# A change to a kernel

A Trainium2 kernel in Tile for eight cores. Each change is traced through the code before it is run; then its result is given, and at the end why.

## The inputs

From the reference program:

~~~python
D_MODEL = 1024
BATCH = 1
SEQ = 512
DEPTH = 2
N_MIXERS = 2
N_NSA_LAYERS = (DEPTH + N_MIXERS - 1) // N_MIXERS
N_DIFF_LAYERS = DEPTH // N_MIXERS
REL_BUCKETS = 32
REL_MAX_DIST = 128
N_BIAS_MAPS = 16
NSA_HEADS = 16
NSA_GROUPS = 4
NSA_HPG = NSA_HEADS // NSA_GROUPS
NSA_HEAD_DIM = D_MODEL // NSA_HEADS
NSA_WIDTH = NSA_HEADS * NSA_HEAD_DIM
NSA_KV = NSA_GROUPS * NSA_HEAD_DIM
CMP_BLOCK = 32
CMP_STRIDE = 16
CMP_HIDDEN = 2 * NSA_HEAD_DIM
SEL_BLOCK = 64
SEL_TOPK = 8
WINDOW = 512
NSA_QBLOCK = 64
NSA_SPLIT_SIZES = [NSA_WIDTH] + [NSA_KV] * 6 + [3 * NSA_HEADS, NSA_WIDTH]
NSA_IN = sum(NSA_SPLIT_SIZES)
DIFF_HEADS = 8
DIFF_HALF = D_MODEL // (2 * DIFF_HEADS)
DIFF_VDIM = 2 * DIFF_HALF
DIFF_WIDTH = DIFF_HEADS * DIFF_VDIM
DIFF_IN = 4 * DIFF_WIDTH
DIFF_QBLOCK = 128
NEG = -1e30
BIG = 1e9
EPS = 1e-6
kernel_name = "hybrid_nsa_diffattn_sandwich"
_drawn_inputs = setup_float32
def setup_float32(seed: int = 0) -> dict:
    key = jax.random.key(0)
    ks = jax.random.split(key, 20)
    nrm = jax.random.normal
    f32 = jnp.float32
    A, Bn = N_NSA_LAYERS, N_DIFF_LAYERS
    ld = CMP_BLOCK * NSA_HEAD_DIM
    return {
        "x": nrm(ks[0], (BATCH, SEQ, D_MODEL), f32),
        "rel_bias_table": 0.3 * nrm(ks[1], (REL_BUCKETS, N_BIAS_MAPS), f32),
        "norm_pre": 1.0 + 0.05 * nrm(ks[2], (DEPTH, D_MODEL), f32),
        "norm_post": 1.0 + 0.05 * nrm(ks[3], (DEPTH, D_MODEL), f32),
        "nsa_w_in": nrm(ks[4], (A, D_MODEL, NSA_IN), f32) * D_MODEL ** -0.5,
        "nsa_cmp_pe_k": 0.5 * nrm(ks[5], (A, CMP_BLOCK, NSA_HEAD_DIM), f32),
        "nsa_cmp_w1_k": nrm(ks[6], (A, ld, CMP_HIDDEN), f32) * ld ** -0.5,
        "nsa_cmp_w2_k": nrm(ks[7], (A, CMP_HIDDEN, NSA_HEAD_DIM), f32) * CMP_HIDDEN ** -0.5,
        "nsa_cmp_pe_v": 0.5 * nrm(ks[8], (A, CMP_BLOCK, NSA_HEAD_DIM), f32),
        "nsa_cmp_w1_v": nrm(ks[9], (A, ld, CMP_HIDDEN), f32) * ld ** -0.5,
        "nsa_cmp_w2_v": nrm(ks[10], (A, CMP_HIDDEN, NSA_HEAD_DIM), f32) * CMP_HIDDEN ** -0.5,
        "nsa_w_out": nrm(ks[11], (A, NSA_WIDTH, D_MODEL), f32) * NSA_WIDTH ** -0.5,
        "diff_w_in": nrm(ks[12], (Bn, D_MODEL, DIFF_IN), f32) * D_MODEL ** -0.5,
        "diff_lambda_q1": 0.1 * nrm(ks[13], (Bn, DIFF_HALF), f32),
        "diff_lambda_k1": 0.1 * nrm(ks[14], (Bn, DIFF_HALF), f32),
        "diff_lambda_q2": 0.1 * nrm(ks[15], (Bn, DIFF_HALF), f32),
        "diff_lambda_k2": 0.1 * nrm(ks[16], (Bn, DIFF_HALF), f32),
        "diff_subln": 1.0 + 0.05 * nrm(ks[17], (Bn, DIFF_WIDTH), f32),
        "diff_w_out": nrm(ks[18], (Bn, DIFF_WIDTH, D_MODEL), f32) * DIFF_WIDTH ** -0.5,
    }
def setup_float32(seed=0):
    import zlib
    import numpy as np
    out = dict(_drawn_inputs(seed))
    spreads = {}
    factors = {'diff_lambda_k1': 2.86, 'diff_lambda_k2': 3.076}
    for name, (base, spread) in spreads.items():
        noise = np.random.default_rng([zlib.crc32(name.encode()), seed]).standard_normal(out[name].shape)
        drawn = base * np.exp(spread * noise) if base else spread * noise
        out[name] = __import__('jax').numpy.asarray(drawn.astype(out[name].dtype))
    for name, factor in factors.items():
        out[name] = (out[name] * factor).astype(out[name].dtype)
    return out
def setup_inputs():
    return {k: jnp.asarray(v).astype(jnp.bfloat16) for k, v in setup_float32(0).items()}
~~~

## The kernel

This version passes the check below.

~~~python
import math
import numpy as np
import ml_dtypes
from concourse import mybir
import concourse.bass as bass
BF = mybir.dt.bfloat16
F32 = mybir.dt.float32
AF = mybir.ActivationFunctionType
OP = mybir.AluOpType
AX = mybir.AxisListType
RG = [list(range(8))]
MESH = ("core_a", "core_b", "hbm")
EPS = 1e-6
NEG = -1e30
LAMBDA_INIT = 0.8 - 0.6 * math.exp(-0.3)
NJ = 1040
J0 = 32
WX = 872
XNEAR = 225
def input_shard_spec():
    return {"rel_bias_table": (None, MESH)}
def _rel_bucket(n):
    n = np.maximum(n, 0)
    nf = np.maximum(n, 1).astype(np.float32)
    large = 16 + (np.log(nf / np.float32(16)) / np.float32(math.log(8.0)) * np.float32(16)).astype(np.int32)
    return np.where(n < 16, n, np.minimum(large, 31))
def _consts():
    dist = 512 - np.arange(NJ)
    onehot = np.zeros((33, NJ), np.float32)
    for j, d in enumerate(dist):
        onehot[32 if d < 0 else int(_rel_bucket(np.array(d))), j] = 1.0
    rev = np.zeros((128, 2, 128), np.float32)
    for p in range(128):
        for hh in range(2):
            rev[p, hh, 127 - (hh * 64 + p % 64)] = 1.0
    ident = np.eye(128, dtype=np.float32)
    m = np.arange(128)
    quad = (m[:, None] % 32 == m[None, :] % 32).astype(np.float32)
    blk = np.zeros((128, 4), np.float32)
    for p in range(128):
        if p % 32 != 31:
            blk[p, p // 32] = 1.0
    anyc = np.ones((128, 1), np.float32)
    anyc[:31, 0] = 0.0
    f = np.concatenate([quad, blk, anyc], axis=1)
    b = np.concatenate([rev.reshape(128, 256), ident], axis=1).astype(ml_dtypes.bfloat16)
    return onehot.astype(ml_dtypes.bfloat16), b, f
def kernel(tc, ins, outs):
    nc = tc.nc
    V, A, G, PE = nc.vector, nc.scalar, nc.gpsimd, nc.tensor
    onehot_np, cb_np, cf_np = _consts()
    onehot_d = nc.inline_tensor(onehot_np, name="c_onehot")
    cb_d = nc.inline_tensor(cb_np, name="c_bf")
    cf_d = nc.inline_tensor(cf_np, name="c_f32")
    rv_d = nc.dram_tensor("rv_scratch", [2, NJ], BF)
    x = ins["x"][0]
    w_in = ins["nsa_w_in"][0].rearrange("(k p) c -> p k c", p=128)
    dw_in = ins["diff_w_in"][0].rearrange("(k p) c -> p k c", p=128)
    with tc.sbuf_pool(name="sb", bufs=1) as sb, \
         tc.psum_pool(name="p_s", bufs=4) as p_s, \
         tc.psum_pool(name="p_m", bufs=2) as p_m, \
         tc.psum_pool(name="p_o", bufs=2) as p_o:
        def T(shape, dt, name):
            return sb.tile(shape, dt, name=name)
        def MM(shape, name, dt=F32):
            return p_m.tile(shape, dt, name=name, tag="mm")
        def SS(shape, name, dt=F32):
            return p_s.tile(shape, dt, name=name, tag="ss")
        def OO(shape, name):
            return p_o.tile(shape, F32, name=name, tag="oo")
        warm = T([128, 512], BF, "warm")
        V.memset(warm[:], 0.0)
        ones = T([128, 128], BF, "ones")
        V.memset(ones[:], 1.0)
        mhalf = T([128, 4], F32, "mhalf")
        V.memset(mhalf[:], -0.5)
        tab = T([33, 2], BF, "tab")
        V.memset(tab[32:33, :], NEG)
        Vn = T([128, 4, 2, 65], BF, "Vn")
        V.memset(Vn[:, :, :, 64:65], 1.0)
        V2 = T([128, 4, 129], BF, "V2")
        V.memset(V2[:, :, 128:129], 1.0)
        hs = T([128, 2, 32], F32, "hs")
        V.memset(hs[:], 0.0)
        Pc = T([128, 2, 4, 32], BF, "Pc")
        V.memset(Pc[:], 0.0)
        gp8 = T([8, 128], BF, "gp8")
        oneh = T([33, NJ], BF, "oneh")
        cb = T([128, 384], BF, "cb")
        cf = T([128, 133], F32, "cf")
        xn = T([128, 4, 1024], BF, "xn")
        W1 = T([128, 8, 646], BF, "W1")
        A.dma_start(out=cb[:], in_=cb_d[:, :])
        A.dma_start(out=gp8[:], in_=ins["norm_pre"][0].rearrange("(k p) -> k p", p=128))
        G.dma_start(out=tab[0:32, :], in_=ins["rel_bias_table"][:, :])
        G.dma_start(out=oneh[:], in_=onehot_d[:, :])
        for t in range(4):
            nc.sync.dma_start(out=xn[:, t, :], in_=x[128 * t:128 * t + 128, :])
        pid = nc.partition_id()
        grp = pid // 2
        w_kv = w_in[:, :, 1024:2560].rearrange("p k (s c) -> p k s c", s=6)
        def load_kv(dst, first, step):
            for i in range(2):
                nc.sync.dma_start(out=W1[:, :, dst + 64 * i:dst + 64 * i + 64], in_=w_kv[:, :, first + i * step, bass.ds(grp * 64, 64)])
        nc.sync.dma_start(out=W1[:, :, 0:128], in_=w_in[:, :, bass.ds(pid * 128, 128)])
        load_kv(256, 2, 2)
        load_kv(128, 0, 1)
        load_kv(384, 3, 2)
        nc.sync.dma_start(out=W1[:, :, 512:640], in_=w_in[:, :, bass.ds(pid * 128 + 2608, 128)])
        nc.sync.dma_start(out=W1[:, :, 640:646], in_=w_in[:, :, bass.ds(pid * 6 + 2560, 6)])
        rev = cb[:, 0:256].rearrange("p (a b) -> p a b", a=2)
        ident = cb[:, 256:384]
        quad = cf[:, 0:128]
        blk = cf[:, 128:132]
        anyc = cf[:, 132:133]
        C1 = T([128, 32, 128], BF, "C1")
        for i, s in enumerate("kv"):
            nc.sync.dma_start(out=C1[64 * i:64 * i + 64, :, :],
                              in_=ins["nsa_cmp_w1_" + s][0].rearrange("(j d) h -> d j h", d=64))
        WO = T([128, 8, 1024], BF, "WO")
        wo_r = ins["nsa_w_out"][0].rearrange("(k p) c -> p k c", p=128)
        for i in range(4):
            nc.sync.dma_start(out=WO[:, 2 * i:2 * i + 2, :], in_=wo_r[:, 2 * i:2 * i + 2, :])
        D1 = T([128, 8, 4, 128], BF, "D1")
        def load_d1(i):
            nc.sync.dma_start(out=D1[:, :, i, :], in_=dw_in[:, :, bass.ds(pid * 128 + 1024 * i, 128)])
        load_d1(0)
        load_d1(1)
        WO2 = T([128, 8, 1024], BF, "WO2")
        wo2_r = ins["diff_w_out"][0].rearrange("(k p) c -> p k c", p=128)
        def heat(n, tile, width):
            for _ in range(n):
                PE.matmul(tile[:, 0:width], lhsT=warm[:, 0:128], rhs=warm[:, 0:width], start=True, stop=True, skip_group_check=True)
        pb0 = MM([128, 512], "pb0")
        heat(7, pb0, 512)
        rv = T([2, NJ], BF, "rv")
        b31 = T([2, 1], F32, "b31")
        WT = T([128, 2, WX], BF, "WT")
        for i, (a, b) in enumerate(((0, 512), (512, 1024), (1024, NJ))):
            t = pb0 if i == 0 else MM([128, 512], "pbias")
            PE.matmul(t[0:2, 0:b - a], lhsT=tab[:, :], rhs=oneh[:, a:b], start=True, stop=True, skip_group_check=True)
            if i == 0:
                V.tensor_copy(b31[:], t[0:2, 0:1])
            V.tensor_scalar(rv[:, a:b], t[0:2, 0:b - a], b31[:, 0:1], None, op0=OP.subtract)
        G.dma_start(out=rv_d[:, :], in_=rv[:])
        for x0, x1_ in ((XNEAR, 640), (0, XNEAR), (640, WX)):
            for h in range(2):
                base = rv_d[h:h + 1, J0 + x0:J0 + x0 + 1]
                src = bass.AP(tensor=base.tensor, offset=base.offset, ap=[[1, 64], [64, 2], [1, x1_ - x0]])
                G.dma_start(out=WT[64 * h:64 * h + 64, :, x0:x1_], in_=src)
        G.dma_start(out=cf[:], in_=cf_d[:, :])
        pe = T([32, 128], BF, "pe")
        W2k = T([128, 2, 64], BF, "W2k")
        W2v = T([128, 64], BF, "W2v")
        for i, s in enumerate("kv"):
            G.dma_start(out=pe[:, 64 * i:64 * i + 64], in_=ins["nsa_cmp_pe_" + s][0])
        for i in range(2):
            G.dma_start(out=W2k[:, i, :], in_=ins["nsa_cmp_w2_k"][0])
        G.dma_start(out=W2v[:], in_=ins["nsa_cmp_w2_v"][0])
        xres = T([128, 2, 256], BF, "xres")
        gpost = T([128, 2, 256], BF, "gpost")
        gpre2 = T([128, 256], BF, "gpre2")
        for q in range(4):
            sl = slice(32 * q, 32 * q + 32)
            cs = slice(256 * q, 256 * q + 256)
            G.dma_start(out=xres[sl, :, :], in_=x.rearrange("(v t) c -> t v c", v=2)[bass.ds(pid * 32, 32), :, cs])
            G.dma_start(out=gpost[sl, :, :], in_=ins["norm_post"][:, cs].unsqueeze(0).to_broadcast([32, 2, 256]))
            G.dma_start(out=gpre2[sl, :], in_=ins["norm_pre"][1, cs].unsqueeze(0).to_broadcast([32, 256]))
        lamv = T([128, 4, 64], BF, "lamv")
        for i, n in enumerate(("q1", "k1", "q2", "k2")):
            G.dma_start(out=lamv[:, i, :], in_=ins["diff_lambda_" + n][0:1, :].to_broadcast([128, 64]))
        sub = T([128, 128], BF, "sub")
        G.dma_start(out=sub[:], in_=ins["diff_subln"][0:1, bass.ds(pid * 128, 128)].to_broadcast([128, 128]))
        def rsqrt_mean(src, width, name, n=1):
            v = T([128, n], F32, name + "_v")
            r = T([128, n], F32, name + "_r")
            V.tensor_scalar(v[:], src, 1.0 / width, EPS, op0=OP.mult, op1=OP.add)
            G.tensor_tensor(r[:], v[:], mhalf[:, 0:n], op=OP.pow)
            return r
        pgp = MM([128, 8], "pgp", BF)
        PE.transpose(pgp[:], gp8[:], ident[0:8, 0:8])
        gpf = T([128, 8], F32, "gpf")
        V.tensor_copy(gpf[:], pgp[:])
        xg = T([128, 8, 512], BF, "xg")
        xj = T([128, 1024], BF, "xj")
        sx = T([128, 4], F32, "sx")
        rn = T([128, 4], F32, "rn")
        rh = T([128, 4], F32, "rh")
        rq = T([128, 4], F32, "rq")
        rhi = T([128, 4], BF, "rhi")
        rlo = T([128, 4], F32, "rlo")
        dg = T([128, 2, 4, 128], BF, "dg")
        for v in range(2):
            tx = [SS([128, 4, 256], "tx", BF) for i in range(2)]
            for tt in range(2):
                t = 2 * v + tt
                A.activation(xj[:], xn[:, t, :], AF.Square, accum_out=sx[:, t:t + 1])
                for k in range(8):
                    PE.transpose(tx[k // 4][:, k % 4, 128 * tt:128 * tt + 128], xn[:, t, 128 * k:128 * k + 128], ident)
            for k in range(8):
                V.tensor_scalar(xg[:, k, 256 * v:256 * v + 256], tx[k // 4][:, k % 4, :], gpf[:, k:k + 1], None, op0=OP.mult)
            c = slice(2 * v, 2 * v + 2)
            r_ = rsqrt_mean(sx[:, c], 1024, "rn%d" % v, 2)
            V.tensor_copy(rn[:, c], r_[:])
            V.tensor_copy(rhi[:, c], r_[:])
            V.tensor_tensor(rlo[:, c], r_[:], rhi[:, c], op=OP.subtract)
            for t in range(2 * v, 2 * v + 2):
                V.tensor_scalar(dg[:, 0, t, :], ident, rn[:, t:t + 1], None, op0=OP.mult)
                A.activation(dg[:, 1, t, :], ident, AF.Copy, scale=rlo[:, t:t + 1])
        G.tensor_scalar(rh[:], rn[:], 0.5, None, op0=OP.mult)
        G.tensor_scalar(rq[:], rn[:], 0.25, None, op0=OP.mult)
        qT = T([128, 512], BF, "qT")
        KA = T([128, 512], BF, "KA")
        KB = T([128, 512], BF, "KB")
        kvc = T([128, 544], BF, "kvc")
        rb = T([128, 512], F32, "rb")
        def proj1(p_, c0):
            for k in range(8):
                PE.matmul(p_[:], lhsT=W1[:, k, c0:c0 + 128], rhs=xg[:, k, :], start=(k == 0), stop=(k == 7), skip_group_check=True)
        pq_ = MM([128, 512], "pq")
        heat(3, pq_, 512)
        proj1(pq_, 0)
        prb = SS([128, 512], "prb")
        for i in range(2):
            PE.matmul(prb[:], lhsT=ones[:], rhs=dg[:, i].rearrange("p a b -> p (a b)"), start=(i == 0), stop=(i == 1))
        A.activation(rb[:], prb[:], AF.Copy)
        pk_ = MM([128, 512], "pk")
        proj1(pk_, 256)
        V.scalar_tensor_tensor(qT[:], pq_[:], 0.125, rb[:], op0=OP.mult, op1=OP.mult)
        V.tensor_tensor(KA[:], pk_[:], rb[:], op=OP.mult)
        V.tensor_copy(KB[0:64, :], KA[64:128, :])
        A.activation(KB[64:128, :], KA[0:64, :], AF.Copy)
        pkv_ = MM([128, 512], "pkv")
        proj1(pkv_, 128)
        V.tensor_tensor(kvc[:, 0:512], pkv_[:], rb[:], op=OP.mult)
        def scores(q, kk, t, name):
            n = 128 * (t + 1)
            S = [SS([128, 512], "S") for h in range(2)]
            for h in range(2):
                PE.matmul(S[h][:, 0:n], lhsT=q[64 * h:64 * h + 64, 128 * t:128 * t + 128],
                          rhs=kk[h][64 * h:64 * h + 64, 0:n], start=True, stop=False)
            a = max(0, n - 256)
            x0 = XNEAR + (128 if t == 0 else 0)
            for hh in range(2):
                for h in range(2):
                    PE.matmul(S[h][:, a:n], lhsT=rev[64 * h:64 * h + 64, hh, :],
                              rhs=WT[64 * h:64 * h + 64, hh, x0:x0 + n - a], start=False, stop=(hh == 1))
            P = T([128, 2, n], BF, "P" + name)
            for h in range(2):
                nm = T([128, 1], F32, "nm%s%d" % (name, h))
                V.tensor_reduce(nm[:], S[h][:, 0:n], axis=AX.X, op=OP.max, negate=True)
                A.activation(P[:, h, :], S[h][:, 0:n], AF.Exp, bias=nm[:, 0:1])
            return P
        def ptrans(P, t, name):
            m = 2 * (t + 1)
            tp = MM([128, m, 128], "tp", BF)
            Pf = P[:].rearrange("p a b -> p (a b)")
            for i in range(m):
                PE.transpose(tp[:, i, :], Pf[:, 128 * i:128 * i + 128], ident)
            PT = T([128, m, 128], BF, "PT" + name)
            V.tensor_copy(PT[:], tp[:])
            return PT
        kks = {1: (KA, KB), 2: (KB, KA)}
        P1 = {}
        def scores1(b, t):
            P1[b, t] = scores(qT, kks[b], t, "a%d%d" % (b, t))
        tz = T([128, 4, 134], F32, "tz")
        zs = T([128, 4, 128], F32, "zs")
        gr = T([128, 4, 6], F32, "gr")
        def natural1(t):
            p_ = MM([128, 262], "pnat")
            for k in range(8):
                PE.matmul(p_[:], lhsT=xg[:, k, 128 * t:128 * t + 128], rhs=W1[:, k, 384:646], start=(k == 0), stop=(k == 7))
            A.activation(tz[:, t, :], p_[:, 128:262], AF.Tanh, scale=rh[:, t:t + 1])
            V.tensor_scalar(Vn[:, t, :, 0:64], p_[:, 0:128].rearrange("p (a b) -> p a b", a=2), rn[:, t:t + 1], None, op0=OP.mult)
            V.scalar_tensor_tensor(zs[:, t, :], tz[:, t, 0:128], 1.0, p_[:, 128:256], op0=OP.add, op1=OP.mult)
            V.tensor_scalar(gr[:, t, :], tz[:, t, 128:134], 1.0, rq[:, t:t + 1], op0=OP.add, op1=OP.mult)
        ob = T([128, 4, 2, 64], F32, "ob")
        og = T([128, 4, 128], BF, "og")
        def pv1(t):
            O = OO([128, 2, 2, 65], "O")
            for b in (1, 2):
                PT = ptrans(P1[b, t], t, "a%d%d" % (b, t))
                for h in range(2):
                    for kt in range(t + 1):
                        PE.matmul(O[:, b - 1, h, :], lhsT=PT[:, h * (t + 1) + kt, :], rhs=Vn[:, kt, b - 1, :],
                                  start=(kt == 0), stop=(kt == t), skip_group_check=True)
            co = T([128, 2, 2], F32, "co%d" % t)
            V.reciprocal(co[:], O[:, :, :, 64])
            V.tensor_tensor(co[:], co[:], gr[:, t, :].rearrange("p (h b) -> p b h", h=2)[:, 1:3, :], op=OP.mult)
            for h in range(2):
                A.activation(ob[:, t, h, :], O[:, 0, h, 0:64], AF.Copy, scale=co[:, 0, h:h + 1])
                V.scalar_tensor_tensor(ob[:, t, h, :], O[:, 1, h, 0:64], co[:, 1, h:h + 1], ob[:, t, h, :], op0=OP.mult, op1=OP.add)
        he = T([128, 2, 32], F32, "he")
        hb = T([128, 2, 32], BF, "hb")
        kcT = T([128, 32], BF, "kcT")
        hv4 = T([128, 4, 32], BF, "hv4")
        V4 = T([128, 4, 65], BF, "V4")
        cm = T([128, 2, 4], F32, "cm")
        cs_ = T([128, 2, 4, 31], F32, "cs_")
        PcT = T([128, 2, 128], BF, "PcT")
        def compress_a():
            ppe = MM([128, 32], "ppe", BF)
            PE.transpose(ppe[:, :], pe[:, :], ident[0:32, 0:32])
            V.tensor_copy(kvc[:, 512:544], ppe[:, :])
            ph = [SS([128, 33], "ph") for i in range(2)]
            for j in range(32):
                for i in range(2):
                    PE.matmul(ph[i][:], lhsT=C1[64 * i:64 * i + 64, j, :],
                              rhs=kvc[64 * i:64 * i + 64, j:j + 513:16], start=(j == 0), stop=(j == 31))
            for i in range(2):
                hpe = T([128, 1], F32, "hpe%d" % i)
                V.tensor_copy(hpe[:], ph[i][:, 32:33])
                V.tensor_scalar(hs[:, i, 0:31], ph[i][:, 0:31], hpe[:, 0:1], None, op0=OP.add)
            A.activation(he[:], hs[:], AF.Tanh, scale=0.5)
            V.scalar_tensor_tensor(hb[:], he[:], 1.0, hs[:], op0=OP.add, op1=OP.mult)
        def compress_b():
            pk = MM([128, 32], "pkc")
            PE.matmul(pk[:], lhsT=W2k[:].rearrange("p a b -> p (a b)"), rhs=hb[:, 0, :], start=True, stop=True)
            V.tensor_scalar(kcT[:], pk[:], 0.5, None, op0=OP.mult)
            V.tensor_scalar(hv4[:], hb[:, 1:2, :].to_broadcast([128, 4, 32]), 0.5, None, op0=OP.mult)
            pv = MM([128, 64], "pvc")
            PE.matmul(pv[:], lhsT=hv4[:].rearrange("p a b -> p (a b)"), rhs=W2v[:], start=True, stop=True)
            V.tensor_tensor(V4[:, :, 0:64], pv[:].unsqueeze(1).to_broadcast([128, 4, 64]),
                            blk.unsqueeze(2).to_broadcast([128, 4, 64]), op=OP.mult)
            V.tensor_copy(V4[:, :, 64], blk)
        def compress_c():
            Sc = [SS([128, 4, 32], "Sc") for h in range(2)]
            for t in range(4):
                for h in range(2):
                    PE.matmul(Sc[h][:, t, 0:31], lhsT=qT[64 * h:64 * h + 64, 128 * t:128 * t + 128],
                              rhs=kcT[64 * h:64 * h + 64, 0:31], start=True, stop=False, skip_group_check=True)
                for hh in range(2):
                    xc = 384 - 128 * t
                    for h in range(2):
                        PE.matmul(Sc[h][:, t, 0:31], lhsT=rev[64 * h:64 * h + 64, hh, :],
                                  rhs=WT[64 * h:64 * h + 64, hh, xc:xc + 481:16],
                                  start=False, stop=(hh == 1), skip_group_check=True)
            for h in range(2):
                V.tensor_reduce(cm[:, h, :], Sc[h][:, :, 0:31], axis=AX.X, op=OP.max)
                V.tensor_tensor(cs_[:, h], Sc[h][:, :, 0:31], cm[:, h, :].unsqueeze(2).to_broadcast([128, 4, 31]), op=OP.subtract)
            A.activation(Pc[:, :, :, 0:31], cs_[:], AF.Exp)
        def compress_d():
            ptc = MM([128, 2, 128], "ptc", BF)
            for h in range(2):
                PE.transpose(ptc[:, h, :], Pc[:, h].rearrange("p a b -> p (a b)"), ident)
            V.tensor_copy(PcT[:], ptc[:])
        def pvc(v):
            O = OO([128, 2, 2, 65], "Oc")
            for tt in range(2):
                for h in range(2):
                    PE.matmul(O[:, tt, h, :], lhsT=PcT[:, h, :], rhs=V4[:, 2 * v + tt, :], start=True, stop=True, skip_group_check=True)
            co = T([128, 2, 2], F32, "cc%d" % v)
            V.reciprocal(co[:], O[:, :, :, 64])
            V.tensor_tensor(co[:], co[:], gr[:, 2 * v:2 * v + 2, :].rearrange("p t (h b) -> p t h b", h=2)[:, :, :, 0], op=OP.mult)
            if v == 0:
                V.tensor_scalar(co[:, 0, :], co[:, 0, :], anyc, None, op0=OP.mult)
            for tt in range(2):
                t = 2 * v + tt
                for h in range(2):
                    V.scalar_tensor_tensor(ob[:, t, h, :], O[:, tt, h, 0:64], co[:, tt, h:h + 1], ob[:, t, h, :], op0=OP.mult, op1=OP.add)
            V.tensor_tensor(og[:, 2 * v:2 * v + 2, :], ob[:, 2 * v:2 * v + 2].rearrange("p t a b -> p t (a b)"), zs[:, 2 * v:2 * v + 2, :], op=OP.mult)
        def send_heads(src, hv, name):
            pt = MM([128, 2, 128], name + "_pt", BF)
            for i in range(2):
                PE.transpose(pt[:, i, :], src[:, 2 * hv + i, :], ident)
            oT = T([128, 8, 32], BF, name + "_oT")
            V.tensor_copy(oT[:].rearrange("p s f -> p (s f)"), pt[:].rearrange("p a b -> p (a b)"))
            oA = T([128, 8, 32], BF, name + "_oA")
            with tc.collective(replica_groups=RG, shared_outs=[oA[:]], sems=1, stream=name) as cc:
                (recv,) = cc.sems
                inc = cc.remote_dma_broadcast_einops(oA[:], oT[:], remote_sem=recv, rearrange="R p S f -> S p R f")
                cc.wait_inc(recv, inc, acquire=[oA[:]])
            return oA
        def allgather(dst, src, pat, name):
            with tc.collective(replica_groups=RG, shared_outs=[dst[:]], sems=1, stream=name) as cc:
                (recv,) = cc.sems
                inc = cc.remote_dma_broadcast_einops(dst[:], src[:], remote_sem=recv, repeat=pat)
                cc.wait_inc(recv, inc, acquire=[dst[:]])
        def row_rstd(src, name):
            pr = MM([128, 1], name + "_p")
            PE.matmul(pr[:], lhsT=quad, rhs=src, start=True, stop=True)
            return rsqrt_mean(pr[:], 1024, name)
        def out_proj(oA, wo, layer, name, hot=0):
            y = MM([128, 256], name + "_y")
            heat(hot, y, 256)
            for r in range(8):
                for q in range(4):
                    PE.matmul(y[32 * q:32 * q + 32, :], lhsT=oA[:, r, :], rhs=wo[:, r, 256 * q:256 * q + 256],
                              start=(r == 0), stop=(r == 7), skip_group_check=True, tile_position=(0, 32 * q))
            junk = T([128, 256], BF, name + "_junk")
            ss = T([128, 1], F32, name + "_ss")
            A.activation(junk[:], y[:], AF.Square, accum_out=ss[:])
            gy = T([128, 256], F32, name + "_gy")
            V.tensor_tensor(gy[:], y[:], gpost[:, layer, :], op=OP.mult)
            return gy, ss
        def add_norm(gy, ss, resid, odt, name):
            r1 = row_rstd(ss[:], name + "_n")
            res = T([128, 256], odt, name + "_res")
            V.scalar_tensor_tensor(res[:], gy[:], r1[:, 0:1], resid, op0=OP.mult, op1=OP.add)
            return res
        x1 = {}
        U = {}
        u2 = {}
        ss2 = {}
        def bound_a(hv, gy, ss):
            x1[hv] = add_norm(gy, ss, xres[:, hv, :], F32, "o1%d" % hv)
            junk2 = T([128, 256], BF, "junk2%d" % hv)
            ss2[hv] = T([128, 1], F32, "ss2%d" % hv)
            A.activation(junk2[:], x1[hv][:], AF.Square, accum_out=ss2[hv][:])
        def bound_b(hv):
            r2 = row_rstd(ss2[hv][:], "n2%d" % hv)
            u2[hv] = T([128, 2, 128], BF, "u2%d" % hv)
            V.scalar_tensor_tensor(u2[hv][:].rearrange("p a b -> p (a b)"), x1[hv][:], r2[:, 0:1], gpre2[:], op0=OP.mult, op1=OP.mult)
        def bound_c(hv):
            pt = MM([128, 2, 128], "pu2", BF)
            for j in range(2):
                PE.transpose(pt[:, j, :], u2[hv][:, j, :], ident)
            u2T = T([128, 8, 32], BF, "u2T%d" % hv)
            V.tensor_copy(u2T[:].rearrange("p (q j) t -> p j q t", q=4), pt[:].rearrange("p j (q t) -> p j q t", q=4))
            U[hv] = T([128, 8, 8, 32], BF, "U%d" % hv)
            allgather(U[hv], u2T, "R p k f -> S p k R f", "ag%d" % hv)
        q2 = T([128, 512], BF, "q2")
        k2 = T([128, 512], BF, "k2")
        tz2 = T([128, 4, 128], F32, "tz2")
        z2 = T([128, 4, 128], F32, "z2")
        subh = T([128, 128], F32, "subh")
        def proj2(hv, i):
            u, dst = U[hv], (q2, k2)[i]
            p_ = MM([128, 256], "pproj2")
            for k in range(8):
                PE.matmul(p_[:], lhsT=D1[:, k, i, :], rhs=u[:, k, :, :].rearrange("p a b -> p (a b)"), start=(k == 0), stop=(k == 7))
            A.activation(dst[:, 256 * hv:256 * hv + 256], p_[:], AF.Copy, scale=0.125 if i == 0 else 1.0)
        def natural2(t):
            u, tt = U[t // 2], t % 2
            p_ = MM([128, 256], "pnat2")
            for k in range(8):
                PE.matmul(p_[:], lhsT=u[:, k, 4 * tt:4 * tt + 4, :].rearrange("p a b -> p (a b)"), rhs=D1[:, k, 2:4, :], start=(k == 0), stop=(k == 7))
            A.activation(tz2[:, t, :], p_[:, 128:256], AF.Tanh, scale=0.5)
            V.tensor_copy(V2[:, t, 0:128], p_[:, 0:128])
            V.scalar_tensor_tensor(z2[:, t, :], tz2[:, t, :], 1.0, p_[:, 128:256], op0=OP.add, op1=OP.mult)
            G.tensor_tensor(z2[:, t, :], z2[:, t, :], subh[:], op=OP.mult)
        lp = T([128, 2, 64], F32, "lp")
        le = T([128, 2], F32, "le")
        nlam = T([128, 1], F32, "nlam")
        def lam():
            G.tensor_scalar(subh[:], sub[:], 0.5 * (1.0 - LAMBDA_INIT), None, op0=OP.mult)
            for i in range(2):
                G.tensor_tensor(lp[:, i, :], lamv[:, 2 * i, :], lamv[:, 2 * i + 1, :], op=OP.mult)
            V.tensor_reduce(le[:], lp[:], axis=AX.X, op=OP.add)
            A.activation(le[:], le[:], AF.Exp)
            V.tensor_tensor(nlam[:], le[:, 1:2], le[:, 0:1], op=OP.subtract)
            V.tensor_scalar(nlam[:], nlam[:], -LAMBDA_INIT, None, op0=OP.add)
        od = T([128, 4, 128], BF, "od")
        P2 = {}
        def scores2(t):
            P2[t] = scores(q2, (k2, k2), t, "d%d" % t)
        def pv2(t):
            O = OO([128, 2, 129], "O2")
            PT = ptrans(P2[t], t, "d%d" % t)
            for m in range(2):
                for kt in range(t + 1):
                    PE.matmul(O[:, m, :], lhsT=PT[:, m * (t + 1) + kt, :], rhs=V2[:, kt, :],
                              start=(kt == 0), stop=(kt == t), skip_group_check=True)
            cd = T([128, 2], F32, "cd%d" % t)
            V.reciprocal(cd[:], O[:, :, 128])
            V.tensor_tensor(cd[:, 1:2], cd[:, 1:2], nlam[:], op=OP.mult)
            a1 = T([128, 128], F32, "a1%d" % t)
            A.activation(a1[:], O[:, 1, 0:128], AF.Copy, scale=cd[:, 1:2])
            V.scalar_tensor_tensor(a1[:], O[:, 0, 0:128], cd[:, 0:1], a1[:], op0=OP.mult, op1=OP.add)
            jd = T([128, 128], BF, "jd%d" % t)
            sd = T([128, 1], F32, "sd%d" % t)
            A.activation(jd[:], a1[:], AF.Square, accum_out=sd[:])
            rd = rsqrt_mean(sd[:], 128, "rd%d" % t)
            V.scalar_tensor_tensor(od[:, t, :], a1[:], rd[:, 0:1], z2[:, t, :], op0=OP.mult, op1=OP.mult)
        ov = outs[0][0].rearrange("(v r t) c -> v t r c", v=2, t=32)
        def finish(hv, gy, ss):
            fin = add_norm(gy, ss, x1[hv][:], BF, "o2%d" % hv)
            FA = T([128, 8, 256], BF, "FA%d" % hv)
            allgather(FA, fin, "R p f -> S p R f", "fin%d" % hv)
            for q in range(4):
                eng = nc.sync if q % 2 == 0 else nc.scalar
                eng.dma_start(out=ov[hv][:, :, 256 * q:256 * q + 256], in_=FA[32 * q:32 * q + 32, :, :])
        scores1(1, 0)
        scores1(2, 0)
        scores1(1, 1)
        natural1(0)
        scores1(2, 1)
        natural1(1)
        scores1(1, 2)
        natural1(2)
        pv1(0)
        scores1(2, 2)
        pv1(1)
        compress_a()
        scores1(1, 3)
        natural1(3)
        compress_b()
        scores1(2, 3)
        compress_c()
        pv1(2)
        compress_d()
        pvc(0)
        pv1(3)
        oA0 = send_heads(og, 0, "a0")
        pvc(1)
        oA1 = send_heads(og, 1, "a1")
        V.tensor_copy(D1[:, :, 2:4, 0:1].rearrange("p k i c -> p k (i c)"), oA1[:, :, 0:2])
        load_d1(2)
        load_d1(3)
        gy, ss = out_proj(oA0, WO, 0, "o10", 4)
        lam()
        bound_a(0, gy, ss)
        bound_b(0)
        gy, ss = out_proj(oA1, WO, 0, "o11", 4)
        bound_c(0)
        bound_a(1, gy, ss)
        bound_b(1)
        proj2(0, 0)
        proj2(0, 1)
        bound_c(1)
        V.tensor_copy(WO2[:, :, 0:1], U[1][:, 0, :, 0:1])
        for i in range(4):
            nc.sync.dma_start(out=WO2[:, 2 * i:2 * i + 2, :], in_=wo2_r[:, 2 * i:2 * i + 2, :])
        natural2(0)
        natural2(1)
        scores2(0)
        scores2(1)
        proj2(1, 0)
        pv2(0)
        proj2(1, 1)
        pv2(1)
        scores2(2)
        scores2(3)
        natural2(2)
        oB0 = send_heads(od, 0, "b0")
        natural2(3)
        pv2(2)
        gy0, ss0 = out_proj(oB0, WO2, 1, "o20")
        pv2(3)
        oB1 = send_heads(od, 1, "b1")
        finish(0, gy0, ss0)
        gy, ss = out_proj(oB1, WO2, 1, "o21", 8)
        finish(1, gy, ss)
~~~

## The check

Each version is built for the chip and then run in the instruction-level simulator with its race detector on. The run must end, and the outputs must be finite and agree with the reference within bounds. A version can fail by a data race, a semaphore race, a deadlock, NaN or inf, wrong values, a read of memory that it has not written, or a refusal by the build. The simulator fills memory that was never written with NaN and refuses most reads of bytes that still belong to an earlier tile. Tile gives a tile its slot at its first write; tiles of one tag take their slots in the order in which the code first writes them, while other ready work may be reordered; a deadlock over slots is found when the kernel is built.

## Change 1, to the kernel above

~~~diff
--- before.py
+++ after.py
@@ -90,10 +90,10 @@
         cf = T([128, 133], F32, "cf")
         xn = T([128, 4, 1024], BF, "xn")
         W1 = T([128, 8, 646], BF, "W1")
+        A.dma_start(out=tab[0:32, :], in_=ins["rel_bias_table"][:, :])
+        A.dma_start(out=oneh[:], in_=onehot_d[:, :])
         A.dma_start(out=cb[:], in_=cb_d[:, :])
         A.dma_start(out=gp8[:], in_=ins["norm_pre"][0].rearrange("(k p) -> k p", p=128))
-        G.dma_start(out=tab[0:32, :], in_=ins["rel_bias_table"][:, :])
-        G.dma_start(out=oneh[:], in_=onehot_d[:, :])
         for t in range(4):
             nc.sync.dma_start(out=xn[:, t, :], in_=x[128 * t:128 * t + 128, :])
         pid = nc.partition_id()
@@ -117,15 +117,38 @@
         for i, s in enumerate("kv"):
             nc.sync.dma_start(out=C1[64 * i:64 * i + 64, :, :],
                               in_=ins["nsa_cmp_w1_" + s][0].rearrange("(j d) h -> d j h", d=64))
+        nc.sync.dma_start(out=cf[:], in_=cf_d[:, :])
+        pe = T([32, 128], BF, "pe")
+        W2k = T([128, 2, 64], BF, "W2k")
+        W2v = T([128, 64], BF, "W2v")
+        for i, s in enumerate("kv"):
+            nc.sync.dma_start(out=pe[:, 64 * i:64 * i + 64], in_=ins["nsa_cmp_pe_" + s][0])
+        for i in range(2):
+            nc.sync.dma_start(out=W2k[:, i, :], in_=ins["nsa_cmp_w2_k"][0])
+        nc.sync.dma_start(out=W2v[:], in_=ins["nsa_cmp_w2_v"][0])
         WO = T([128, 8, 1024], BF, "WO")
         wo_r = ins["nsa_w_out"][0].rearrange("(k p) c -> p k c", p=128)
         for i in range(4):
             nc.sync.dma_start(out=WO[:, 2 * i:2 * i + 2, :], in_=wo_r[:, 2 * i:2 * i + 2, :])
+        xres = T([128, 2, 256], BF, "xres")
+        gpost = T([128, 2, 256], BF, "gpost")
+        gpre2 = T([128, 256], BF, "gpre2")
+        for q in range(4):
+            sl = slice(32 * q, 32 * q + 32)
+            cs = slice(256 * q, 256 * q + 256)
+            nc.sync.dma_start(out=xres[sl, :, :], in_=x.rearrange("(v t) c -> t v c", v=2)[bass.ds(pid * 32, 32), :, cs])
+            nc.sync.dma_start(out=gpost[sl, :, :], in_=ins["norm_post"][:, cs].unsqueeze(0).to_broadcast([32, 2, 256]))
+            nc.sync.dma_start(out=gpre2[sl, :], in_=ins["norm_pre"][1, cs].unsqueeze(0).to_broadcast([32, 256]))
         D1 = T([128, 8, 4, 128], BF, "D1")
         def load_d1(i):
             nc.sync.dma_start(out=D1[:, :, i, :], in_=dw_in[:, :, bass.ds(pid * 128 + 1024 * i, 128)])
         load_d1(0)
         load_d1(1)
+        lamv = T([128, 4, 64], BF, "lamv")
+        for i, n in enumerate(("q1", "k1", "q2", "k2")):
+            nc.sync.dma_start(out=lamv[:, i, :], in_=ins["diff_lambda_" + n][0:1, :].to_broadcast([128, 64]))
+        sub = T([128, 128], BF, "sub")
+        nc.sync.dma_start(out=sub[:], in_=ins["diff_subln"][0:1, bass.ds(pid * 128, 128)].to_broadcast([128, 128]))
         WO2 = T([128, 8, 1024], BF, "WO2")
         wo2_r = ins["diff_w_out"][0].rearrange("(k p) c -> p k c", p=128)
         def heat(n, tile, width):
@@ -142,35 +165,11 @@
             if i == 0:
                 V.tensor_copy(b31[:], t[0:2, 0:1])
             V.tensor_scalar(rv[:, a:b], t[0:2, 0:b - a], b31[:, 0:1], None, op0=OP.subtract)
-        G.dma_start(out=rv_d[:, :], in_=rv[:])
-        for x0, x1_ in ((XNEAR, 640), (0, XNEAR), (640, WX)):
-            for h in range(2):
-                base = rv_d[h:h + 1, J0 + x0:J0 + x0 + 1]
-                src = bass.AP(tensor=base.tensor, offset=base.offset, ap=[[1, 64], [64, 2], [1, x1_ - x0]])
-                G.dma_start(out=WT[64 * h:64 * h + 64, :, x0:x1_], in_=src)
-        G.dma_start(out=cf[:], in_=cf_d[:, :])
-        pe = T([32, 128], BF, "pe")
-        W2k = T([128, 2, 64], BF, "W2k")
-        W2v = T([128, 64], BF, "W2v")
-        for i, s in enumerate("kv"):
-            G.dma_start(out=pe[:, 64 * i:64 * i + 64], in_=ins["nsa_cmp_pe_" + s][0])
-        for i in range(2):
-            G.dma_start(out=W2k[:, i, :], in_=ins["nsa_cmp_w2_k"][0])
-        G.dma_start(out=W2v[:], in_=ins["nsa_cmp_w2_v"][0])
-        xres = T([128, 2, 256], BF, "xres")
-        gpost = T([128, 2, 256], BF, "gpost")
-        gpre2 = T([128, 256], BF, "gpre2")
-        for q in range(4):
-            sl = slice(32 * q, 32 * q + 32)
-            cs = slice(256 * q, 256 * q + 256)
-            G.dma_start(out=xres[sl, :, :], in_=x.rearrange("(v t) c -> t v c", v=2)[bass.ds(pid * 32, 32), :, cs])
-            G.dma_start(out=gpost[sl, :, :], in_=ins["norm_post"][:, cs].unsqueeze(0).to_broadcast([32, 2, 256]))
-            G.dma_start(out=gpre2[sl, :], in_=ins["norm_pre"][1, cs].unsqueeze(0).to_broadcast([32, 256]))
-        lamv = T([128, 4, 64], BF, "lamv")
-        for i, n in enumerate(("q1", "k1", "q2", "k2")):
-            G.dma_start(out=lamv[:, i, :], in_=ins["diff_lambda_" + n][0:1, :].to_broadcast([128, 64]))
-        sub = T([128, 128], BF, "sub")
-        G.dma_start(out=sub[:], in_=ins["diff_subln"][0:1, bass.ds(pid * 128, 128)].to_broadcast([128, 128]))
+        for h in range(2):
+            for hh in range(2):
+                base = rv[h:h + 1, J0 + 64 * hh:J0 + 64 * hh + 1]
+                src = bass.AP(tensor=base.tensor, offset=base.offset, ap=[list(base.ap[0]), [1, 64], [1, WX]])
+                G.dma_start(out=WT[64 * h:64 * h + 64, hh, :].unsqueeze(0), in_=src)
         def rsqrt_mean(src, width, name, n=1):
             v = T([128, n], F32, name + "_v")
             r = T([128, n], F32, name + "_r")
~~~

### Trace

1. The diff, hunk by hunk.
 - Hunk 1: the loads of `tab[0:32, :]` and `oneh` move from the `G` queue to `A`, ahead of `cb` and `gp8`.
 - Hunk 2: the loads of `cf`, `pe`, `W2k`, `W2v`, `xres`, `gpost`, `gpre2`, `lamv`, `sub` move up and onto `nc.sync`.
 - Hunk 3: the store `rv_d <- rv` and six loads of `WT` from DRAM go. Four SBUF-to-SBUF DMAs on `G` read `rv` directly by a hand-built pattern into `WT[64h:64h+64, hh, :].unsqueeze(0)`. `rv_d` stays declared and unused.
 - No PSUM tile, pool tag or explicit semaphore changes.

2. Hunk 1, `tab`. `V.memset(tab[32:33, :], NEG)` writes partition 32 and the DMA writes partitions 0..31, so the bytes are disjoint. The reader `PE.matmul(t[0:2, 0:b - a], lhsT=tab[:, :], ...)` covers both, and Tile generates waits for both. `oneh` has one writer and the same reader. Source and destination are bf16 (`setup_inputs` casts everything, and `c_onehot` is written as bfloat16), so no cast occurs. The Trainium skill ties casts and accumulating DMAs to the GpSimd queue; a plain copy from the ACT queue is legal.

3. Hunk 2, names and order. `cf_d` and `x` are defined at the top. `pid = nc.partition_id()` stands before the new `xres` load. The first reads of `quad`, `blk` and `anyc` come in helper calls far below; the slices of `cf` are only views. Is `pe` written before its read? Both 64-column halves are loaded by `i = 0, 1`, and `PE.transpose(ppe[:, :], pe[:, :], ident[0:32, 0:32])` comes in `compress_a()`. `W2k` gets halves 0 and 1, `W2v` one load.

4. Hunk 2, loop over q. At q=0, `sl` is 0..31 and `cs` 0..255; at q=2, 64..95 and 512..767; at q=3, 96..127 and 768..1023. All 128 partitions of `xres`, `gpost` and `gpre2` are filled. `xres` reads rows `pid*32 .. pid*32+31`; for pid=7 this ends at 255 inside the 256 rows of each half. `sub` reads columns to 896+128=1024. Dtypes agree: `cf` is F32 from F32, the rest bf16. The repeated names `cs`, `sl`, `s` are rebound as before; no later closure reads them as globals (`cs_` is another name). These checks close.

5. Hunk 2, queue effects. The sync queue carries more DMAs, but is anything there waiting on work behind it? The moved loads write fresh tiles in a `bufs=1` pool, each tile with its own name, so none waits for a release. The first sync DMAs that wait on compute are `load_d1(2)` and `load_d1(3)`, issued after the `V.tensor_copy(D1[:, :, 2:4, 0:1]...)`, long after all moved loads. No cycle forms. The set of SBUF tiles and sizes is the same as before, so space does not grow.

6. Hunk 3, removed waits. The store-to-load dependency through `rv_d` goes with both of its ends. What replaces it is the dependency from the three `V.tensor_scalar(rv[:, a:b], ...)` writes to the DMA reads of `rv`. Does the hand-built pattern still name the tile? `bass.AP(tensor=base.tensor, offset=base.offset, ...)` takes its tensor from `rv[h:h+1, ...]`, so the access is on `rv`'s own handle, and Tile tracks accesses by tensor. The columns read start at 32 or 96 and run past 512 and 1024, so they meet all three writers. How the tracker bounds such a pattern is not printed.

7. Hunk 3, source bounds. The pattern is one partition, then `[1, 64]`, then `[1, 872]`. For hh=0 the columns are 32 .. 32+63+871=966. For hh=1 they are 96 .. 96+63+871=1030. The row has `NJ = 1040` elements, so nothing runs past it. Later dims step one element in the partition, which is the form the Trainium skill allows: partition from dim 0, later dims inside the row. A source may repeat elements; only a destination must not.

8. Hunk 3, values. Before: `WT[64h+p, hh, x] = rv[h, 32 + x + p + 64*hh]`, from `[[1, 64], [64, 2], [1, len]]` on a base at `J0 + x0`. Now: base `J0 + 64*hh`, plus p, plus x. For h=1, hh=1, p=63, x=871 both give rv[1, 1030]; for h=0, hh=0, p=0, x=225 both give rv[0, 257]. The same bytes arrive. The four destinations `(h, hh)` cover 128 partitions × 2 × 872, complete and disjoint. All readers of `WT`, for example `WT[..., xc:xc + 481:16]` with top column 384+480=864, stay inside.

9. Hunk 3, destination form. `WT[64*h:64*h+64, hh, :].unsqueeze(0)` has shape [1, 64, 872], matching the source's [1, 64, 872]. Now the partitions are the second listed dim. The Trainium skill's DMA page warns that an SBUF-side pattern whose non-leading dim steps whole partitions builds and runs but mis-addresses, since the DGE takes the partition from dim 0. Does that apply? The example there is a real blocked dim, `(k p) f -> p k f`, with a leading count above 1. Here the leading dim has count 1, so the partition dim is the slowest dim that moves; the engine split is likewise chosen from the slowest non-size-1 dim, 64 on both sides, so k=16. If the unit dim is dropped in lowering, the destination is the plain [64, 872] form. If it is kept and the partition comes strictly from it, 64 rows would land along one partition, and partitions 1..63 of `WT` would stay unwritten. Whether the unit dim is dropped is in the builder and not printed. Under flat addressing the target bytes are exactly the intended ones. This suspicion remains open, as a risk and not a demonstrated fault.

10. Hunk 3, cost and engine. Each DMA moves 64 rows of 1744 bytes, one contiguous run per row on each side, far below any descriptor limit. The `G` queue has fewer DMAs than before. Both sides are bf16 and SBUF, which a DMA can reach.

11. Reads of `WT` in `scores`. The first user needs `x0 = XNEAR + 128 = 353` up to 480 on both hh. Earlier the near part came in a separate DMA; now it waits for whole rows of all four. That delays the start and orders nothing wrongly. The second `scores` operand, `rev`, is a slice of `cb`, still loaded on `A`.

12. Weighing. Loads moved between queues keep their writers, shapes and dtypes; the bias data map element for element; source columns end at 1030 of 1040. The one risk is the new destination with its unit leading dim: `WT[64 * h:64 * h + 64, hh, :].unsqueeze(0)`. It would be met as a read of unwritten `WT` or a refusal. The size-1 count and the matching dims of 64 and 872 on both sides speak for correct addressing. The forecast is a pass, with that access as the riskiest point.

Verdict before the run: it passes the check (chance of passing: 60 in 100).

### Result

The version was refused by the build.

~~~text
ValueError: I-215: neuron-cc cannot compile the DMA traced at kernel.py:201. Its destination access pattern on WT_205 is [[1, 1], [1744, 64], [1, 872]] ([step, count] in elements, after Bass reshaped it to match the other side), starting at element 0. Dim 0 has a step of 1, but dim 0 on SB visits partitions, which are 1744 elements apart in this tensor. To stay inside one partition, make that partition dim 0 with a count of 1 and put the steps in later dims, for example tile[p : p + 1, :].rearrange("o (a b) -> o a b", b=...). To visit several partitions, step a multiple of 1744 elements, or issue one DMA for each step of dim 0.
~~~

## Trying a fix

The refused destination on WT is [[1, 1], [1744, 64], [1, 872]]. WT has 2 * 872 = 1744 elements per partition, so `WT[64 * h:64 * h + 64, hh, :].unsqueeze(0)` puts the 64 partitions in dim 1, behind a unit dim of step 1; element 0 makes it the h = 0, hh = 0 copy. Step 9 left that form open. The change set it off by matching the source, one `rv` row read at 64 shifts. Dropping `unsqueeze` alone leaves the source with its partition in a unit dim. Both sides need partitions in dim 0. Doubling supplies that: rows 0 to s-1, read s columns later, become rows s to 2s-1. One row of WX + 127 = 999 elements per h serves both hh values, 64 columns apart, without the DRAM scratch.

~~~diff
--- before.py
+++ after.py
@@ -159,5 +159,5 @@
         rv = T([2, NJ], BF, "rv")
         b31 = T([2, 1], F32, "b31")
-        WT = T([128, 2, WX], BF, "WT")
+        WT = T([128, WX + 127], BF, "WT")
         for i, (a, b) in enumerate(((0, 512), (512, 1024), (1024, NJ))):
             t = pb0 if i == 0 else MM([128, 512], "pbias")
@@ -167,8 +167,9 @@
             V.tensor_scalar(rv[:, a:b], t[0:2, 0:b - a], b31[:, 0:1], None, op0=OP.subtract)
         for h in range(2):
-            for hh in range(2):
-                base = rv[h:h + 1, J0 + 64 * hh:J0 + 64 * hh + 1]
-                src = bass.AP(tensor=base.tensor, offset=base.offset, ap=[list(base.ap[0]), [1, 64], [1, WX]])
-                G.dma_start(out=WT[64 * h:64 * h + 64, hh, :].unsqueeze(0), in_=src)
+            G.dma_start(out=WT[64 * h:64 * h + 1, :], in_=rv[h:h + 1, J0:J0 + WX + 127])
+        for s in (1, 2, 4, 8, 16, 32):
+            w = WX + 128 - 2 * s
+            for h in range(2):
+                G.dma_start(out=WT[64 * h + s:64 * h + 2 * s, 0:w], in_=WT[64 * h:64 * h + s, s:s + w])
         def rsqrt_mean(src, width, name, n=1):
             v = T([128, n], F32, name + "_v")
@@ -244,5 +245,5 @@
                 for h in range(2):
                     PE.matmul(S[h][:, a:n], lhsT=rev[64 * h:64 * h + 64, hh, :],
-                              rhs=WT[64 * h:64 * h + 64, hh, x0:x0 + n - a], start=False, stop=(hh == 1))
+                              rhs=WT[64 * h:64 * h + 64, 64 * hh + x0:64 * hh + x0 + n - a], start=False, stop=(hh == 1))
             P = T([128, 2, n], BF, "P" + name)
             for h in range(2):
@@ -334,5 +335,5 @@
                     for h in range(2):
                         PE.matmul(Sc[h][:, t, 0:31], lhsT=rev[64 * h:64 * h + 64, hh, :],
-                                  rhs=WT[64 * h:64 * h + 64, hh, xc:xc + 481:16],
+                                  rhs=WT[64 * h:64 * h + 64, 64 * hh + xc:64 * hh + xc + 481:16],
                                   start=False, stop=(hh == 1), skip_group_check=True)
             for h in range(2):
~~~

Every bias DMA is now a plain slice with partitions in dim 0 on both sides. At step s the source ends at column 1000 - s, the width the previous step wrote; row 63 keeps 936 columns, and the highest one read is 928. WT shrinks from 1744 to 999 elements per partition. The six dependent rounds stay within one tile, ordered by Tile. A fault hidden in the moved loads is the main remaining risk, so a pass is likely. Chance of passing: 88 in 100.

The patched version passed the check.

The run confirms that slice destinations with the partitions in dim 0 build and give right values; the patched version was not run on a chip. The patch cures the fault and keeps the direct SBUF reads. It gives up four independent DMAs for 14, twelve of them in six dependent rounds. "Both sides need partitions in dim 0" holds, but the refused version's source already met it with its one partition. Dropping `unsqueeze` alone was not tried.

## Why change 1 failed

The Trainium skill's DMA page gives the rule: on the SBUF side the partition comes from dim 0 alone, and a later dim may not step whole partitions. The build's message adds that a dim 0 whose step is not a whole row is refused. Before the change the 64 partitions stood in dim 0 of `WT[64 * h:64 * h + 64, :, x0:x1_]`, and the hand-built shifts were on the DRAM side, in `rv_d`.

On a chip. The build refuses this version, so no program exists and nothing reaches a chip.

The trace in hindsight. Step 9 found the place and cited the right rule, then left it open: "This suspicion remains open, as a risk and not a demonstrated fault." It leaned on the leading count of 1 and on the unit dim perhaps being dropped in lowering. The count does not move the partitions into dim 0, and the message shows the unit dim kept. That the bytes would be right under flat addressing was no support, because the skill gives the partition to dim 0 alone. The printed shapes already showed the partition step behind a unit dim; the unit dim's step of 1, and that the build refuses it, come only from the message.

Step 12 named "a refusal" as one outcome and still forecast a pass, counting the matching 64 and 872 in favour, though equal shapes do not make the addressing legal. Step 7 applied the rule correctly to the source `rv`, but step 9 did not hold the destination to it. Step 6 has a slip that did not decide the run: only the columns for hh = 1 run past 1024. Those for hh = 0 end at 966, as step 7 counts, so these reads meet only the first two of the three writers. The patched version passed with the moved loads of hunks 1 and 2 in place.

To carry over. When a DMA operand in SBUF is given an extra leading dim to match a hand-built pattern on the other side, write out its [step, count] list and check that the partition step stands in dim 0; a leading count of 1 does not excuse partition steps in a later dim.
